# A change to a kernel

A Trainium2 kernel in Tile. Each change is traced through the code before it is run; then its result is given, and at the end why.

## The inputs

From the reference program:

~~~python
D_MODEL = 2048
BATCH = 1
SEQ = 256
DEPTH = 2
N_A_LAYERS = DEPTH // 2
N_B_LAYERS = DEPTH - N_A_LAYERS
EPS = 1e-6
GLA_HEADS = 4
GLA_KEY_DIM = D_MODEL // 2
GLA_VAL_DIM = D_MODEL
GLA_HEAD_K = GLA_KEY_DIM // GLA_HEADS
GLA_HEAD_V = GLA_VAL_DIM // GLA_HEADS
GLA_GATE_RANK = 16
GLA_GATE_NORMALIZER = 16.0
GLA_CHUNK = 64
MOBA_HEADS = 16
MOBA_HEAD_DIM = D_MODEL // MOBA_HEADS
MOBA_BLOCK = 256
MOBA_TOPK = 3
MOBA_Q_CHUNK = 32
REL_BUCKETS = 32
REL_MAX_DISTANCE = 128
FFN_HIDDEN = ((8 * D_MODEL // 3 + 255) // 256) * 256
CONV_WIDTH = 3
kernel_name = "yoco_gla_moba_convffn_t5bias"
_drawn_inputs = setup_inputs
def setup_inputs(seed: int = 0) -> dict:
    key = jax.random.key(seed)
    ks = jax.random.split(key, 21)
    f32 = jnp.float32
    def nrm(k, shape, scale):
        return jax.random.normal(k, shape, f32) * scale
    def gain(k, shape):
        return 1.0 + 0.02 * jax.random.normal(k, shape, f32)
    D, KD, VD, R = D_MODEL, GLA_KEY_DIM, GLA_VAL_DIM, GLA_GATE_RANK
    HD = MOBA_HEADS * MOBA_HEAD_DIM
    F = FFN_HIDDEN
    return {
        "x": nrm(ks[0], (BATCH, SEQ, D), 1.0),
        "gla_norm": gain(ks[1], (N_A_LAYERS, D)),
        "gla_w_in": nrm(ks[2], (N_A_LAYERS, D, 2 * KD + 2 * VD), D ** -0.5),
        "gla_gk_w1": nrm(ks[3], (N_A_LAYERS, D, R), D ** -0.5),
        "gla_gk_w2": nrm(ks[4], (N_A_LAYERS, R, KD), R ** -0.5),
        "gla_gk_b": nrm(ks[5], (N_A_LAYERS, KD), 0.1),
        "gla_o_norm": gain(ks[6], (N_A_LAYERS, GLA_HEAD_V)),
        "gla_w_out": nrm(ks[7], (N_A_LAYERS, VD, D), VD ** -0.5),
        "kv_norm": gain(ks[8], (D,)),
        "kv_w": nrm(ks[9], (D, 2 * HD), D ** -0.5),
        "k_norm_w": gain(ks[10], (MOBA_HEAD_DIM,)),
        "moba_norm": gain(ks[11], (N_B_LAYERS, D)),
        "moba_w_q": nrm(ks[12], (N_B_LAYERS, D, HD), D ** -0.5),
        "moba_q_norm": gain(ks[13], (N_B_LAYERS, MOBA_HEAD_DIM)),
        "moba_w_out": nrm(ks[14], (N_B_LAYERS, HD, D), HD ** -0.5),
        "rel_bias": nrm(ks[15], (REL_BUCKETS, MOBA_HEADS), 0.2),
        "ffn_norm": gain(ks[16], (DEPTH, D)),
        "ffn_w_up": nrm(ks[17], (DEPTH, D, 2 * F), D ** -0.5),
        "ffn_conv_w": nrm(ks[18], (DEPTH, CONV_WIDTH, 2 * F), CONV_WIDTH ** -0.5),
        "ffn_conv_b": nrm(ks[19], (DEPTH, 2 * F), 0.02),
        "ffn_w_down": nrm(ks[20], (DEPTH, F, D), F ** -0.5),
    }
def setup_inputs(seed=0):
    import zlib
    import numpy as np
    out = dict(_drawn_inputs(seed))
    spreads = {}
    factors = {'gla_o_norm': 4.389,
     'kv_norm': 8.0,
     'k_norm_w': 8.0,
     'moba_norm': 8.0,
     'moba_q_norm': 8.0,
     'ffn_norm': 3.051,
     'ffn_conv_b': 3.02,
     'rel_bias': 3.101}
    for name, (base, spread) in spreads.items():
        noise = np.random.default_rng([zlib.crc32(name.encode()), seed]).standard_normal(out[name].shape)
        drawn = base * np.exp(spread * noise) if base else spread * noise
        out[name] = __import__('jax').numpy.asarray(drawn.astype(out[name].dtype))
    for name, factor in factors.items():
        out[name] = (out[name] * factor).astype(out[name].dtype)
    return out
~~~

## The kernel

This version passes the check below.

~~~python
import math
from contextlib import ExitStack, nullcontext
import concourse.bass as bass
import concourse.tile as tile
from concourse import mybir
from concourse._compat import with_exitstack
F32 = mybir.dt.float32
F32R = mybir.dt.float32r
I32 = mybir.dt.int32
AF = mybir.ActivationFunctionType
OP = mybir.AluOpType
AX = mybir.AxisListType
PSUM = bass.MemoryType.PSUM
DRAM = bass.MemoryType.DRAM
D = 2048
S = 256
KT = D // 128
NP = KT // 2
KD = 1024
VD = 2048
GH = 4
HV = VD // GH
MH = 16
F = 5632
FT = F // 128
EPS = 1e-6
NEG = -3.0e38
C_GN, C_KVN, C_MN, C_FN, C_ON, C_KN, C_QN, C_CW = 0, 16, 32, 48, 80, 84, 85, 86
C_CB = C_CW + 2 * 3 * 2 * FT
NC_COLS = C_CB + 2 * 2 * FT
def _order(text):
    return [(int(k.rstrip("+^")), k[len(k.rstrip("+^")):]) for k in text.split()]
EARLY = (1, 3, 5, 7)
ASIDE = (9, 11, 13, 15, 16)
MADE = (9, 11, 13, 17, 15, 16, 19, 12, 14, 10)
FIRST = "0 1+ 2 3^ 4 5+ 7^ 6 9+ 11^ 8 13+ 15^ 10 16+ 17^ 14 19+ 18 12^ 20 21"
ORDERS = [[_order(FIRST), _order("0 2 4 6 1+ 3^ 8 5+ 7^ 10 9+ 11^ 14 13+ 15^ 16+ 18 17^ 19+ 12^ 20 21")],
          [_order(FIRST), _order("0 1+ 3^ 2 5+ 7^ 4 9+ 11^ 6 13+ 15^ 8 16+ 17^ 18 19+ 12^ 14^ 10^ 20 21")]]
def _tail(order):
    return min(3, len(order) - 1 - max(i for i, (_, seven) in enumerate(order) if seven))
class WeightStream:
    AHEAD = 2
    def __init__(self, tc, raw, parts):
        self.tc, self.nc, self.raw, self.parts = tc, tc.nc, raw, parts
        self.chunks, self.halves = [], []
        self.tiles, self.split = {}, {}
        self.n_dma = self.n_split = 0
        self.cuts, self.lead = {}, {}
        self.loads, self.holds, self.between = [], {}, {}
        self.quads, self.slot, self.high = set(), None, None
    def _chunk(self, rows, a, b, *halves, deep=True, slots=False):
        self.halves += [(len(self.chunks), *half, deep) for half in halves]
        self.chunks.append((rows, a, b, slots, len(self.halves) - 1))
    @staticmethod
    def rows(w, g, c0, n=2048):
        return w[g, 128 * c0:128 * (c0 + n)].rearrange("(p c) -> p c", p=128)
    def add(self, w, g, cols, deep):
        for c0 in range(0, cols, 2048):
            n = min(2048, cols - c0)
            self._chunk(self.rows(w, g, c0, n), 0, n, *((o, 1024) for o in range(0, n, 1024)), deep=deep)
    def add_quads(self, w, g, order, parked):
        for i, (_, seven) in enumerate(order):
            rows = self.rows(w, g, 2048 * i)
            self.quads |= {len(self.chunks), len(self.chunks) + bool(seven)}
            if seven:
                self._chunk(rows, 512, 2048, (0, 512), (512, 1024))
                self._chunk(parked[g, i], 0, 2048, (0, 1024), (1024, 1024), slots=seven == "^")
            else:
                self._chunk(rows, 0, 2048, (0, 1024), (1024, 1024))
    def start(self, engine, dst, src):
        d = engine.dma_start(dst, src)
        n = len(self.loads)
        self.loads.append(d.ins)
        if n in self.holds:
            self.tc.add_manual_dep(d.ins, self.loads[self.holds[n]].name,
                                   mybir.DependencyInfo(mybir.DependencyClass.Sync, mybir.DependencyReason.DATA))
        return d
    def queue(self):
        return self.tc.issue_after(self.high.ins) if self.high and self.n_split < 20 else nullcontext()
    def _dma(self, upto):
        while self.n_dma < min(upto, len(self.chunks)):
            rows, a0, b0, slots, _ = self.chunks[self.n_dma]
            if slots:
                t = [self.slot([128, 1024], F32, "sums") for _ in range(2)]
                for i in range(2):
                    self.nc.sync.dma_start(t[i], rows[:, 1024 * i:1024 * i + 1024])
            else:
                t = self.raw.tile([128, 2048], F32, name="wraw")
                for a, b in self.cuts.get(self.n_dma, ((0, b0 - a0),)):
                    self.start(self.nc.sync, t[:, a:b], rows[:, a0 + a:a0 + b])
                    for job in self.lead.get((self.n_dma, a), ()):
                        job()
            self.tiles[self.n_dma] = t
            self.n_dma += 1
    def prefetch(self, i):
        nc = self.nc
        while self.n_split < len(self.halves):
            n = self.n_split
            c, o, width, deep = self.halves[n]
            if n > i + self.AHEAD + deep:
                break
            self._dma(c + 1)
            t = self.tiles[c]
            src = t[o // 1024] if isinstance(t, list) else t[:, o:o + width]
            if deep and n % 4 == 3:
                hi, lo = self.slot([128, 1024], F32R, "whi"), self.slot([128, 1024], F32R, "wlo")
            else:
                hi = self.parts.tile([128, 1024], F32R, name="whi")
                lo = self.parts.tile([128, 1024], F32R, name="wlo")
            for a, b in ((0, 512), (512, 1024)) if n < 4 else ((0, src.shape[1]),):
                with self.queue():
                    self.high = nc.scalar.copy(hi[:, a:b], src[:, a:b])
                for job in self.between.get((n, a), ()):
                    job()
                self.low = nc.vector.tensor_sub(lo[:, a:b], src[:, a:b], hi[:, a:b].bitcast(F32))
            self.split[n] = (hi, lo)
            self.n_split += 1
            if self.chunks[c][-1] == n:
                del self.tiles[c]
                self._dma(c + (6 if c in self.quads else 4))
    def get(self, i, less=0):
        self.prefetch(i - less)
        return self.split.pop(i)
@with_exitstack
def trunk(ctx: ExitStack, tc: tile.TileContext, xT, cst, msk, w1p, w2a, w_k, w_qa, w_v2, w_v, w_g, w_go,
          w_up0, w_dn0, w_kk, w_kv, w_mq, w_mo, w_up1, w_dn1, rel, onehot, out):
    nc = tc.nc
    V, A, T = nc.vector, nc.scalar, nc.tensor
    keep = ctx.enter_context(tc.tile_pool(name="keep", bufs=1))
    big = ctx.enter_context(tc.tile_pool(name="big", bufs=36))
    raw = ctx.enter_context(tc.tile_pool(name="raw", bufs=4))
    parts = ctx.enter_context(tc.tile_pool(name="parts", bufs=3))
    tmp = ctx.enter_context(tc.tile_pool(name="tmp", bufs=6))
    small = ctx.enter_context(tc.tile_pool(name="small", bufs=2))
    acc_ps = ctx.enter_context(tc.tile_pool(name="acc_ps", bufs=3, space=PSUM))
    mis_ps = ctx.enter_context(tc.tile_pool(name="mis_ps", bufs=2, space=PSUM))
    dram = ctx.enter_context(tc.tile_pool(name="dram", bufs=1, space=DRAM))
    def slot(shape, dt, name):
        return big.tile(shape, dt, name=name, tag="slot")
    def temp(name, shape=(128, 2, S), dt=F32):
        return tmp.tile(list(shape), dt, name=name, tag="temp")
    def bank(name, shape):
        return mis_ps.tile(list(shape), F32, name=name, tag="bank")
    ws = WeightStream(tc, raw, parts)
    ahead = [[(g, i) for g, order in enumerate(orders) for i, (_, seven) in enumerate(order) if seven]
             for orders in ORDERS]
    parked = []
    for layer, todo in enumerate(ahead):
        t = dram.tile([len(todo), 128, 2048], F32, name=f"tsum{layer}")
        parked.append({at: t[n] for n, at in enumerate(todo)})
    plan = [(w_v2, 1, 16384), (w_v, 2, 8192), (w_k, 4, 4096), (w_qa, 4, 4096), (w_g, 8, 4096), (w_go, 8, 4096),
            (w_up0, FT, 4096), (w_dn0, 2, None),
            (w_mq, 4, 8192), (w_kk, 4, 8192), (w_kv, 4, 8192), (w_mo, 8, 4096),
            (w_up1, FT, 4096), (w_dn1, 2, None)]
    for w, groups, cols in plan:
        for g in range(groups):
            if cols:
                ws.add(w, g, cols, w in (w_k, w_qa, w_g, w_go, w_up0, w_mo, w_up1))
            else:
                layer = int(w is w_dn1)
                ws.add_quads(w, g, ORDERS[layer][g], parked[layer])
    ws.slot = slot
    hs = [slot([128, 2, 2, S], F32, f"h{p}") for p in range(NP // 2)]
    h = [hs[p // 2][:, p % 2] for p in range(NP)]
    cs = keep.tile([128, NC_COLS], F32, name="cs")
    mk = keep.tile([128, 256], F32, name="mk")
    ones = keep.tile([128, 128], F32R, name="ones")
    one = keep.tile([128, 1], F32, name="one")
    kqw = keep.tile([128, 1], F32, name="kqw")
    mhalf = keep.tile([128, 8], F32, name="mhalf")
    V.memset(ones.bitcast(F32), 1.0)
    idle = slot([128, 512], F32R, "idle")
    nc.gpsimd.memset(idle.bitcast(F32), 0.0)
    junk = bank("junk", (128, 512))
    for _ in range(7):
        T.matmul(junk, ones, idle, start=True, stop=True)
    V.memset(one, 1.0)
    gn = keep.tile([128, KT], F32, name="gn")
    A.dma_start(gn, cst[:, C_GN:C_GN + KT])
    A.preload_act_table_set("natural_log_exp_and_others")
    V.memset(mhalf, -0.5)
    def load_x(p):
        for i in range(2) if p == 0 else (slice(0, 2),):
            ws.start(nc.sync if p else A, h[p][:, i], xT[p].rearrange("a (b c) -> a b c", b=2)[:, i])
    ws.cuts = {0: ((0, 512), (512, 1024), (1024, 1536), (1536, 2048)), 1: ((0, 1024), (1024, 2048)),
               2: ((0, 1024), (1024, 2048))}
    ws.holds = {4: 0, 5: 2, 6: 3, 7: 4, 8: 5, 9: 6, 10: 7, 11: 8, 12: 9, 13: 10, 14: 11, 21: 18, 22: 18, 23: 18, 24: 18}
    for p, at in ((0, (0, 0)), (1, (0, 1024)), (2, (1, 0)), (3, (1, 1024)), (4, (2, 1024)), (5, (3, 0)), (6, (4, 0)),
                  (7, (5, 0))):
        ws.lead.setdefault(at, []).append(lambda p=p: load_x(p))
    w1f = slot([128, KT, 16], F32, "w1f")
    w2s = slot([17, KD], F32, "w2s")
    def load_rest():
        ws.start(nc.sync, w1f.rearrange("a b c -> a (b c)"), w1p)
        ws.start(nc.sync, w2s, w2a)
        ws.start(nc.sync, cs, cst)
        ws.start(nc.sync, mk, msk)
    ws.lead[6, 0] = [load_rest]
    ws._dma(3)
    ident = mk[:, 0:128]
    tri = mk[:, 128:256].bitcast(I32)
    def col(c):
        return gn[:, c - C_GN:c - C_GN + 1] if C_GN <= c < C_GN + KT else cs[:, c:c + 1]
    def make_xw(p, c, name):
        x = slot([128, 2, 2 * S], F32R, name)
        for i in range(2):
            n = col(c + 2 * p + i)
            if p == i == 0 and c == C_GN:
                V.tensor_scalar(x[:, i, :S], h[p][:, i, :], n, None, op0=OP.mult)
            elif c == C_GN:
                with ws.queue():
                    ws.high = A.activation(x[:, i, :S], h[p][:, i, :], AF.Copy, scale=n)
            else:
                A.activation(x[:, i, :S], h[p][:, i, :], AF.Copy, scale=n)
            V.scalar_tensor_tensor(x[:, i, S:], h[p][:, i, :], n, x[:, i, :S].bitcast(F32),
                                   op0=OP.mult, op1=OP.subtract)
        return x
    def add_squares(p, acc):
        if p == 0:
            with ws.queue():
                A.activation(acc, h[p], AF.Square)
        else:
            sq = temp("hsq")
            with ws.queue():
                A.activation(sq, h[p], AF.Square)
            V.tensor_add(acc, acc, sq)
    def rsqrt(dst, src, scale, shape):
        m = temp("rs_m", shape)
        V.tensor_scalar(m, src, scale, EPS, op0=OP.mult, op1=OP.add)
        y = temp("rs_y", shape)
        A.activation(y, m, AF.Ln)
        A.activation(y, y, AF.Exp, scale=-0.5)
        u = temp("rs_u", shape)
        A.activation(u, y, AF.Square)
        V.tensor_mul(u, u, m)
        V.tensor_scalar(u, u, -0.5, 1.5, op0=OP.mult, op1=OP.add)
        V.tensor_mul(dst, y, u)
    def spread_sum(ps, sq):
        halves_ = temp("sum_parts", dt=F32R)
        split(halves_[:, 0], halves_[:, 1], sq)
        for i in range(2):
            T.matmul(ps, ones, halves_[:, i], start=i == 0, stop=i == 1)
    def token_rstd(acc, columns):
        ps = bank("sum_h", (128, S + 2))
        V.tensor_add(acc[:, 0], acc[:, 0], acc[:, 1])
        spread_sum(ps[:, :S], acc[:, 0])
        n = S + 2 if columns else S
        if columns:
            sum_columns(ps[:, S:], acc)
        r = small.tile([128, S + 2], F32, name="rstd_h")
        rsqrt(r[:, :n], ps[:, :n], 1.0 / D, (128, n))
        return r[:, :S], r[:, S:]
    def sum_columns(ps, acc):
        for t in range(2):
            T.matmul(ps[:, t:t + 1], acc[:, 0, 128 * t:128 * t + 128], one, start=True, stop=True)
    def column_rstd(acc):
        ps = bank("sum_h", (128, 2))
        V.tensor_add(acc[:, 0], acc[:, 0], acc[:, 1])
        sum_columns(ps, acc)
        m, r = (small.tile([128, 2], F32, name=n) for n in ("mean_h", "col_h"))
        V.tensor_scalar(m, ps, 1.0 / D, EPS, op0=OP.mult, op1=OP.add)
        nc.gpsimd.tensor_tensor(r, m, mhalf[:, :2], op=OP.pow)
        return r
    cur = [0]
    later = []
    def after(steps, job):
        later.append((cur[0] + steps, job))
    def make_ahead(layer, w, first, every):
        def work(at):
            t = raw.tile([128, 2048], F32, name="wraw")
            b12, b11, b22, b21 = (t[:, 512 * i:512 * i + 512] for i in range(4))
            jobs = [lambda: V.tensor_sub(b22, b22, b12), lambda: V.tensor_sub(b12, b12, b11),
                    lambda: V.tensor_add(b11, b22, b11), lambda: V.tensor_sub(b21, b21, b11)]
            nc.sync.dma_start(t, ws.rows(w, at[0], 2048 * at[1]))
            for i, job in enumerate(jobs):
                after(4 + i, job)
            after(8, lambda: nc.gpsimd.dma_start(parked[layer][at], t))
        for i, at in enumerate(ahead[layer]):
            after(first + every * i, lambda at=at: work(at))
    def step(less=0):
        due = [job for at, job in later if at <= cur[0]]
        later[:] = [(at, job) for at, job in later if at > cur[0]]
        for job in due:
            job()
        halves_ = ws.get(cur[0], less)
        cur[0] += 1
        return halves_
    def gemm(xs, kts):
        ps = acc_ps.tile([128, 2, 512], F32, name="acc")
        for q0 in range(0, kts, 8):
            two = [step(), step(1)]
            tiles_ = [(q0 + 4 * i + k, b, i, k * 256 + b * 128) for i in range(2) for k in range(4) for b in range(2)]
            for kt, b, i, c in tiles_:
                T.matmul(ps[:, b, :], two[i][0][:, c:c + 128], xs(kt), start=kt == 0, stop=False)
            for kt, b, i, c in tiles_:
                T.matmul(ps[:, b, :S], two[i][1][:, c:c + 128], xs(kt)[:, :S], start=False, stop=kt == kts - 1)
        ws.prefetch(cur[0])
        return ps
    def gemm_tok(xs, groups=1):
        out_ = [acc_ps.tile([128, 2, 512], F32, name="acc") for _ in range(groups)]
        for q0 in range(0, KT, 2):
            for ps in out_:
                hi, lo = step()
                for ks in ((0,), (1,)) if cur[0] < 5 and groups > 1 else ((0, 1),):
                    tiles_ = [(q0 + k, t, k * 512) for k in ks for t in range(2)]
                    for x0 in (0, S):
                        for kt, t, c in tiles_:
                            T.matmul(ps[:, t, :], xs(kt)[:, x0 + 128 * t:x0 + 128 * t + 128], hi[:, c:c + 512],
                                     start=kt == 0 and x0 == 0, stop=False)
                    for kt, t, c in tiles_:
                        T.matmul(ps[:, t, :], xs(kt)[:, 128 * t:128 * t + 128], lo[:, c:c + 512],
                                 start=False, stop=kt == KT - 1)
        ws.prefetch(cur[0])
        return out_ if groups > 1 else out_[0]
    def rows(xs):
        return lambda kt: xs[kt // 2][:, kt % 2, :]
    def both(ps, name):
        t = temp(name)
        A.copy(t, ps[:, :, S:])
        V.tensor_add(t, t, ps[:, :, :S])
        return t
    def bc(r):
        return r[:, None, :S].to_broadcast([128, 2, S])
    def residual(ps, p):
        V.tensor_add(h[p], h[p], ps[:, :, S:])
        V.tensor_add(h[p], h[p], ps[:, :, :S])
    def split(dst_hi, dst_lo, src):
        A.copy(dst_hi, src)
        V.tensor_sub(dst_lo, src, dst_hi.bitcast(F32))
    class Norm:
        def __init__(self, c, name, rows=True, columns=False):
            self.c, self.name, self.rows, self.columns, self.xs = c, name, rows, columns, []
            self.acc = keep.tile([128, 2, S], F32, name="acc_sq", tag="acc_sq")
        def operand(self, p):
            self.xs.append(make_xw(p, self.c, self.name))
        def feed(self, p):
            self.operand(p)
            add_squares(p, self.acc)
        def close(self):
            if self.rows:
                self.rstd, self.col = token_rstd(self.acc, self.columns)
            else:
                self.col = column_rstd(self.acc)
    make_ahead(0, w_dn0, 24, 11)
    nrm = Norm(C_GN, "xw", columns=True)
    ws.between = {(0, 0): [lambda: nrm.operand(0)], (1, 512): [lambda: nrm.operand(1)]}
    ws.prefetch(0)
    for p in range(2, NP):
        after(2 * p - 3, lambda p=p: nrm.operand(p))
    for p in range(NP):
        after(8 + p, lambda p=p: add_squares(p, nrm.acc))
    after(17, nrm.close)
    xs = rows(nrm.xs)
    vg0 = [slot([128, 2, 512], F32R, f"vg0{hd}") for hd in range(GH)]
    vg1 = [slot([128, 2, 512], F32, f"vg1{i}") for i in range(2)]
    vg = [(vg0[hd], vg1[hd // 2][:, hd % 2, :]) for hd in range(GH)]
    def v_out(v, ps, n):
        r0, r1 = (n.col[:, t:t + 1] for t in range(2))
        A.activation(v[0][:, 0, :], ps[:, 0, :], AF.Copy, scale=r0)
        V.scalar_tensor_tensor(v[0][:, 1, :], ps[:, 0, :], r0, v[0][:, 0, :].bitcast(F32),
                               op0=OP.mult, op1=OP.subtract)
        A.activation(v[1], ps[:, 1, :], AF.Copy, scale=r1)
    def mix(out_, v, n, ph, pl, p1):
        vh, vl = v[0][:, 0, n:n + 128], v[0][:, 1, n:n + 128]
        T.matmul(out_, vh, ph, start=True, stop=False)
        T.matmul(out_, vh, pl, start=False, stop=False)
        T.matmul(out_, vl, ph, start=False, stop=False)
        T.matmul(out_[:, 128:], v[1][:, n:n + 128], p1, start=False, stop=True)
    w1s = [slot([128, 8, 128], F32R, f"w1s{i}") for i in range(2)]
    w2t = slot([81, KD], F32R, "w2t")
    zst = slot([81, S], F32R, "zst")
    for t in w1s + [w2t, zst]:
        nc.gpsimd.memset(t.bitcast(F32), 0.0)
    smask = slot([128, 2 * S], F32, "smask")
    nc.gpsimd.memset(smask, 1.0)
    nc.gpsimd.memset(smask.rearrange("p (c j) -> p c j", j=64)[:, :, 0:1], 0.0)
    zaug = slot([17, S], F32, "zaug")
    nc.gpsimd.memset(zaug, 1.0)
    la = [slot([128, 2, 2 * S], F32, f"la{i}") for i in range(2)]
    ng = [slot([128, 2, 2 * S], F32, f"ng{i}") for i in range(2)]
    bt = [slot([128, 2, 2 * S], F32, f"bcum{i}") for i in range(2)]
    bcum = [bt[hd // 2][:, hd % 2].rearrange("p (a b) -> p a b", a=2) for hd in range(GH)]
    def gate_rank():
        zps = bank("z", (128, 512))
        for kt in range(KT):
            T.matmul(zps, w1s[kt // 8][:, kt % 8, :], xs(kt), start=kt == 0, stop=kt == KT - 1)
        zt, zl = temp("zt", (16, S)), temp("zl", (16, S))
        A.copy(zt, zps[:16, S:])
        A.copy(zl, zps[32:48, :S])
        V.tensor_add(zt, zt, zl)
        V.tensor_add(zt, zt, zps[:16, :S])
        V.tensor_mul(zaug[:16, :], zt, nrm.rstd[:16, :S])
        A.copy(zst[0:17], zaug)
        A.copy(zst[32:49], zaug)
        V.tensor_sub(zst[64:81], zaug, zst[0:17].bitcast(F32))
    def gate_logits(hd):
        gp = bank("gk", (128, 2, S))
        for i in range(2):
            T.matmul(gp[:, i, :], w2t[:, (2 * hd + i) * 128:(2 * hd + i + 1) * 128], zst,
                     start=True, stop=True)
        gp = gp.rearrange("p a b -> p (a b)")
        A.activation(la[hd // 2][:, hd % 2], gp, AF.Abs)
        A.activation(ng[hd // 2][:, hd % 2], gp, AF.Relu, scale=-1.0 / 16.0)
    def gate_decay():
        for i in range(2):
            A.activation(la[i], la[i], AF.Exp, scale=-1.0)
        for i in range(2):
            A.activation(la[i], la[i], AF.Ln, bias=1.0)
            V.scalar_tensor_tensor(la[i], la[i], -1.0 / 16.0, ng[i], op0=OP.mult, op1=OP.subtract)
        for hd in range(GH):
            V.tensor_tensor_scan(bt[hd // 2][:, hd % 2], smask, la[hd // 2][:, hd % 2], 0.0, OP.mult, OP.add)
    def gate_split():
        for i in range(2):
            split(w1s[i][:, :, :16], w1s[i][:, :, 32:48], w1f[:, 8 * i:8 * i + 8, :])
        A.copy(w2t[0:17], w2s)
        A.copy(w2t[64:81], w2s)
        V.tensor_sub(w2t[32:49], w2s, w2t[0:17].bitcast(F32))
    after(12, gate_split)
    after(19, gate_rank)
    for hd in range(GH):
        after(21 + hd, lambda hd=hd: gate_logits(hd))
    after(26, gate_decay)
    for hd, ps in enumerate(gemm_tok(xs, 2)):
        after(2 * hd + 1, lambda hd=hd, ps=ps: v_out(vg[hd], ps, nrm))
    for hd in (2, 3):
        ps = gemm_tok(xs)
        after(0, lambda hd=hd, ps=ps: v_out(vg[hd], ps, nrm))
    def chunks(t):
        return t.rearrange("p a (c j) -> p a c j", j=64)
    def tiles(t):
        return t.rearrange("p a (c j) -> p a c j", j=128)
    kie, qq, dec = [], [], []
    for hd in range(GH):
        ps = gemm(xs, KT)
        rstd = nrm.rstd
        k = both(ps, "k")
        V.tensor_mul(k, k, bc(rstd))
        b = bcum[hd]
        d = small.tile([128, 2, 4], F32, name="dec", bufs=4)
        last = chunks(b)[:, :, :, 63:64]
        A.activation(d[:, :, :, None], last, AF.Exp)
        ke = slot([128, 2, 2, 2, 128], F32, "kie")
        qk = slot([128, 2, 2 * S], F32, "qq")
        eb = temp("eb")
        A.activation(eb, b, AF.Exp, scale=-1.0)
        V.tensor_mul(ke[:, :, :, 0, :], tiles(k), tiles(eb))
        A.copy(ke[:, :, :, 1, 64:], ke[:, :, :, 0, 64:])
        db = temp("db")
        V.tensor_sub(chunks(db), last.to_broadcast([128, 2, 4, 64]), chunks(b))
        A.activation(db, db, AF.Exp)
        V.tensor_mul(ke[:, :, :, 1, :64], tiles(k)[:, :, :, :64], tiles(db)[:, :, :, :64])
        V.tensor_mul(qk[:, :, 384:448], ke[:, :, 0, 1, :64], d[:, :, 1:2].to_broadcast([128, 2, 64]))
        V.tensor_mul(qk[:, :, 448:512], k[:, :, 64:128], db[:, :, 64:128])
        kie.append(ke)
        qq.append(qk)
        dec.append(d)
    att = slot([128, 2, 512], F32, "att")
    nc.gpsimd.memset(att, 0.0)
    attr = slot([128, 2, 2, S], F32R, "attr")
    rstd_o = slot([128, GH, S], F32, "rstd_o")
    heads = [{} for _ in range(GH)]
    def gla_scores(hd):
        ke, qk = kie[hd], qq[hd]
        sp = bank("sT", (128, 384))
        jobs = [(0, 64, lambda a: ke[:, a, 0, 0, :], 0), (64, 128, lambda a: ke[:, a, 0, 1, :], 64),
                (128, 256, lambda a: qk[:, a, 384:512], 256),
                (256, 320, lambda a: ke[:, a, 1, 0, :], 128), (320, 384, lambda a: ke[:, a, 1, 1, :], 192)]
        for c0, c1, lhs, q0 in jobs:
            for a in range(2):
                T.matmul(sp[:, c0:c1], lhs(a), qk[:, a, q0:q0 + c1 - c0], start=a == 0, stop=a == 1)
        at = att[:, hd % 2, :]
        for c0 in (0, 256):
            V.copy_predicated(at[:, c0:c0 + 128], tri, sp[:, c0:c0 + 128])
        A.copy(at[:, 128:256], sp[:, 128:256])
        split(attr[:, hd % 2, 0], attr[:, hd % 2, 1], at[:, 0:256])
    def gla_values(hd):
        at, v = att[:, hd % 2, :], vg[hd]
        o = slot([128, 4, S], F32, "o")
        sq = slot([128, 4, S], F32, "osq")
        for c in range(2):
            op = bank("oT", (128, 2, S))
            for i in range(2):
                n = (2 * c + i) * 128
                mix(op[:, i, :], v, n, attr[:, hd % 2, 0], attr[:, hd % 2, 1], at[:, 256:384])
            A.copy(o[:, 2 * c:2 * c + 2, :], op)
            A.activation(sq[:, 2 * c:2 * c + 2, :], op, AF.Square)
        V.tensor_add(sq[:, 0:2, :], sq[:, 0:2, :], sq[:, 2:4, :])
        V.tensor_add(sq[:, 0, :], sq[:, 0, :], sq[:, 1, :])
        heads[hd]["o"], heads[hd]["sq"] = o, sq
    def gla_norm(hd):
        sq = heads[hd].pop("sq")
        rp = bank("sum_o", (128, S))
        spread_sum(rp, sq[:, 0, :])
        r = rstd_o[:, hd, :]
        rsqrt(r, rp, 1.0 / HV, (128, S))
        heads[hd]["r"] = r
    for hd in range(GH):
        ps = gemm(xs, KT)
        q = both(ps, "q")
        V.scalar_tensor_tensor(q, q, 1.0 / 16.0, bc(rstd), op0=OP.mult, op1=OP.mult)
        eb = temp("eb")
        A.activation(eb, bcum[hd], AF.Exp)
        qk = qq[hd]
        V.tensor_mul(qk[:, :, :S], q, eb)
        A.copy(qk[:, :, 256:320], qk[:, :, 128:192])
        V.tensor_mul(qk[:, :, 320:384], qk[:, :, 192:256], dec[hd][:, :, 2:3].to_broadcast([128, 2, 64]))
        for lag, job in ((2, gla_scores), (4, gla_values), (6, gla_norm)):
            after(lag, lambda job=job, hd=hd: job(hd))
    go = []
    for hd in range(GH):
        for c in range(2):
            ps = gemm(xs, KT)
            g = both(ps, "g")
            V.tensor_mul(g, g, bc(rstd))
            A.activation(g, g, AF.Silu)
            V.tensor_mul(g, g, bc(heads[hd]["r"]))
            for i in range(2):
                V.scalar_tensor_tensor(g[:, i, :], heads[hd]["o"][:, 2 * c + i, :], col(C_ON + 2 * c + i),
                                       g[:, i, :], op0=OP.mult, op1=OP.mult)
            gx = slot([128, 2, 2 * S], F32R, "go")
            split(gx[:, :, :S], gx[:, :, S:], g)
            go.append(gx)
    def project(xs, kts, norms):
        for p in range(NP):
            ps = gemm(xs, kts)
            residual(ps, p)
            for n in norms:
                n.feed(p)
        for n in norms:
            after(2, n.close)
    combos = {}
    rooms = []
    aside = dram.tile([2, len(ASIDE), 128, 768], F32R, name="aside")
    def room(k, hid_k, kept):
        n = len(combos)
        if n % 4 < 3:
            rooms.append(slot([128, 4, 2, 128], F32R, "comb"))
            combos[k] = [(rooms[-1][:, f, 0], rooms[-1][:, f, 1]) for f in range(3)]
        else:
            combos[k] = [(c[:, 3, 0], c[:, 3, 1]) for c in rooms[-3:]]
        combos[k].append((hid_k[:, 0, 128:S], hid_k[:, 0, S + 128:]) if kept else
                         (rooms[-1][:, 3, 0], rooms[-1][:, 3, 1]))
        return rooms[-1] if n % 4 < 3 else None
    def sums(halves_):
        (a0, a1), (b0, b1) = halves_
        t = temp("comb", (128, 4, 128))
        V.tensor_add(t[:, 0], a1, b1)
        V.tensor_sub(t[:, 1], t[:, 0], a0)
        V.tensor_sub(t[:, 2], a0, a1)
        V.tensor_sub(t[:, 3], b0, t[:, 1])
        return t
    def combine(k, hid_k, halves_, kept=True):
        t = sums(halves_)
        own = room(k, hid_k, kept)
        if own is not None and not kept:
            return split(own[:, :, 0], own[:, :, 1], t)
        if own is not None:
            split(own[:, 0:3, 0], own[:, 0:3, 1], t[:, 0:3])
        else:
            for f in range(3):
                split(*combos[k][f], t[:, f])
        split(*combos[k][3], t[:, 3])
    def put_aside(layer, k, hid_k, halves_):
        t = sums(halves_)
        c = slot([128, 3, 2, 128], F32R, "aside")
        split(c[:, :, 0], c[:, :, 1], t[:, 0:3])
        nc.gpsimd.dma_start(aside[layer, ASIDE.index(k)], c.rearrange("a b c d -> a (b c d)"))
        split(hid_k[:, 0, 128:S], hid_k[:, 0, S + 128:], t[:, 3])
    def take_back(layer, k, hid_k):
        own = room(k, hid_k, True)
        nc.gpsimd.dma_start(own[:, 0:3].rearrange("a b c d -> a (b c d)"), aside[layer, ASIDE.index(k)])
    def combine_parts(k, hid, kept):
        t = temp("whole")
        V.tensor_add(t, hid[k][:, :, :S], hid[k][:, :, S:])
        combine(k, hid[k], [(t[:, i, :128], t[:, i, 128:]) for i in range(2)], kept)
    def ffn(layer, nrm, then):
        xs = rows(nrm.xs)
        hid = []
        combos.clear()
        whole = [None, None]
        cw = C_CW + layer * 3 * 2 * FT
        cb = C_CB + layer * 2 * FT
        for j in range(FT):
            ps = gemm(xs, KT)
            t = both(ps, "up")
            V.tensor_mul(t, t, bc(nrm.rstd))
            au = temp("au")
            for i in range(2):
                n = i * FT + j
                A.activation(au[:, i, :], t[:, i, :], AF.Identity, bias=col(cb + n),
                             scale=col(cw + 2 * 2 * FT + n))
                V.scalar_tensor_tensor(au[:, i, 1:], t[:, i, :S - 1], col(cw + 2 * FT + n), au[:, i, 1:],
                                       op0=OP.mult, op1=OP.add)
                V.scalar_tensor_tensor(au[:, i, 2:], t[:, i, :S - 2], col(cw + n), au[:, i, 2:],
                                       op0=OP.mult, op1=OP.add)
            A.activation(au[:, 0, :], au[:, 0, :], AF.Silu)
            V.tensor_mul(au[:, 0, :], au[:, 0, :], au[:, 1, :])
            if j % 2 == 0:
                hid.append(slot([128, 2, 2 * S], F32R, "hid"))
            split(hid[-1][:, j % 2, :S], hid[-1][:, j % 2, S:], au[:, 0, :])
            whole[j % 2] = (au[:, 0, :128], au[:, 0, 128:])
            if j % 2 and j // 2 in EARLY:
                combine(j // 2, hid[-1], whole)
            if j % 2 and j // 2 in ASIDE:
                put_aside(layer, j // 2, hid[-1], whole)
        then(hid)
    def down(layer, hid, ready, jobs):
        sevens = [{k for k, seven in order if seven} for order in ORDERS[layer]]
        done = set(EARLY)
        for b, order in enumerate(ORDERS[layer]):
            new = [k for k, seven in order if seven and k not in done]
            done |= set(new)
            todo = dict(jobs.get(b, {}))
            new.sort(key=MADE.index)
            for i, k in enumerate(new):
                kept = k in sevens[-1]
                todo.setdefault(i, []).append(
                    (lambda k=k: take_back(layer, k, hid[k])) if k in ASIDE else
                    (lambda k=k, kept=kept: combine_parts(k, hid, kept)))
            low = acc_ps.tile([128, 2, 512], F32, name="acc")
            p = {2: low[:, 0], 3: low[:, 1], 4: bank("p4", (128, 512)), 8: bank("p8", (128, 512))}
            left = dict.fromkeys(range(1, 9), 0)
            for k, seven in order:
                for n in ((1, 5, 7, 6, 4, 3, 2) if seven else (2, 3, 4, 8, 2, 3, 4, 8)):
                    left[n] += 3
            begun = set()
            def prods(*todo):
                w = step()
                for n, _, _ in todo:
                    if n not in p:
                        two = acc_ps.tile([128, 2, 512], F32, name="acc")
                        p.update({n: two[:, 0], {1: 6, 5: 7}[n]: two[:, 1]})
                for xi, wi in ((0, 0), (1, 0), (0, 1)):
                    for n, x, f in todo:
                        left[n] -= 1
                        T.matmul(p[n], x[xi], w[wi][:, 512 * f:512 * f + 512], start=n not in begun, stop=left[n] == 0)
                        begun.add(n)
            def part(k, i, t):
                x = hid[k][:, i, 128 * t:]
                return x[:, :128], x[:, S:S + 128]
            def comb(k, f):
                return combos[k][f]
            last = max(i for i, (k, seven) in enumerate(order) if seven)
            tail = [k for k, _ in order[len(order) - _tail(order):]]
            for i, (k, seven) in enumerate(order[:len(order) - len(tail)]):
                for job in todo.get(i, ()):
                    job()
                if seven:
                    prods((1, part(k, 0, 0), 0))
                    prods((3, comb(k, 3), 0), (2, part(k, 1, 0), 1))
                    prods((6, comb(k, 1), 1), (5, comb(k, 0), 0))
                    prods((7, comb(k, 2), 0), (4, part(k, 1, 1), 1))
                else:
                    for a in range(2):
                        prods(*((n, part(k, a, t), f)
                                for n, t, f in ((2, 0, a), (3, 0, 1 - a), (4, 1, a), (8, 1, 1 - a))))
                if i == last:
                    sums = ready(b, p)
            for f, (n0, n1) in enumerate(((2, 4), (3, 8))):
                for i, k in enumerate(tail):
                    for job in todo.get((f, i), ()):
                        job()
                    prods(*((n, part(k, a, t), a) for a in range(2) for n, t in ((n0, 0), (n1, 1))))
                if f:
                    ws.prefetch(cur[0])
                sums(f, (n0, n1))
    def u_sums(p, r):
        u3 = temp("u3", (128, 512))
        if r is None:
            r = [temp(f"c{i}", (128, 512)) for i in (0, 1)] + [u3, temp("c3", (128, 512))]
            A.copy(r[0], p[1])
            V.tensor_add(r[1], r[0], p[6])
            V.tensor_add(u3, r[1], p[7])
            V.tensor_add(r[1], r[1], p[5])
            V.tensor_add(r[3], u3, p[5])
            return r
        u2 = temp("u2", (128, 512))
        A.copy(u2, p[1])
        V.tensor_add(r[0], r[0], p[1])
        V.tensor_add(u2, u2, p[6])
        V.tensor_add(u3, u2, p[7])
        V.tensor_add(r[2], r[2], u3)
        V.tensor_add(u2, u2, p[5])
        V.tensor_add(u3, u3, p[5])
        V.tensor_add(r[1], r[1], u2)
        V.tensor_add(r[3], r[3], u3)
        return r
    hscr = dram.tile([2, 128, D], F32, name="hscr")
    def turn_h(c, t):
        tp = bank("hT", (128, 512))
        for i in range(4):
            T.transpose(tp[:, 128 * i:128 * i + 128], h[2 * c + i // 2][:, i % 2, 128 * t:128 * t + 128], ident)
        x = temp("hT", (128, 512))
        A.copy(x, tp)
        nc.gpsimd.dma_start(hscr[t, :, 512 * c:512 * c + 512], x)
    def last_down(hid):
        def ready(b, p):
            r = []
            for t in range(2):
                for c in range(2):
                    x = temp("res", (128, 512))
                    nc.gpsimd.dma_start(x, hscr[t, :, 1024 * b + 512 * c:1024 * b + 512 * c + 512])
                    r.append(x)
            u_sums(p, r)
            def end(c, ns):
                for t, n in enumerate(ns):
                    x = r[2 * t + c]
                    V.tensor_add(x, x, p[n])
                    c0 = 1024 * b + 512 * c
                    (A if n == 8 else nc.sync).dma_start(out[t, :, c0:c0 + 512], x)
            return end
        down(1, hid, ready, {})
    hspill = dram.tile([NP, 128, 2 * S], F32, name="hspill")
    def park(p):
        nc.gpsimd.dma_start(hspill[p], h[p].rearrange("a b c -> a (b c)"))
    def first_down(hid, nrm):
        blocks = {}
        def ready(b, p):
            blocks[b] = r = u_sums(p, None)
            def end(c, ns):
                for t, n in enumerate(ns):
                    V.tensor_add(r[2 * t + c], r[2 * t + c], p[n])
            return end
        def back(q, where):
            r = blocks[q // 4]
            tp = where()
            c, i0 = q % 4 // 2, q % 2 * 2
            for i in range(2):
                for t in range(2):
                    T.transpose(tp[:, i, 128 * t:128 * t + 128],
                                r[2 * t + c][:, 128 * (i0 + i):128 * (i0 + i) + 128], ident)
            V.tensor_add(h[q], h[q], tp)
        def load_back(m):
            hs[m] = slot([128, 2, 2, S], F32, "h")
            for q in (2 * m, 2 * m + 1):
                h[q] = hs[m][:, q % 2]
                nc.gpsimd.dma_start(h[q], hspill[q].rearrange("a (b c) -> a b c", b=2))
        pair = []
        def in_acc():
            if not pair:
                two = acc_ps.tile([128, 2, 512], F32, name="acc")
                pair.extend(two[:, i].rearrange("p (a b) -> p a b", a=2) for i in range(2))
            return pair.pop(0)
        jobs = {}
        for i, job, n in ((0, load_back, 0), (0, load_back, 1), (2, back, 0), (2, back, 1), (3, back, 2), (3, back, 3),
                          (4, nrm.feed, 0), (6, nrm.feed, 1), (8, nrm.feed, 2), (10, nrm.feed, 3),
                          (15, load_back, 2), (16, load_back, 3)):
            jobs.setdefault(i, []).append(lambda job=job, n=n: job(n, in_acc) if job is back else job(n))
        down(0, hid, ready, {1: jobs})
        def last_back(q):
            back(q, lambda: bank("hf", (128, 2, S)))
            nrm.feed(q)
        for q in range(4, NP):
            after(q - 3, lambda q=q: last_back(q))
        after(5, nrm.close)
    n_ffn = Norm(C_FN, "xw")
    project(rows(go), KT, [n_ffn])
    for p in range(NP):
        after(6 + 2 * p, lambda p=p: park(p))
    n_q = Norm(C_MN, "xw", rows=False, columns=True)
    ffn(0, n_ffn, lambda hid: first_down(hid, n_q))
    with tc.issue_after(ws.low.ins):
        V.scalar_tensor_tensor(kqw, col(C_KN), 128.0 ** -0.5, col(C_QN), op0=OP.mult, op1=OP.mult)
    bias = []
    def bias_rows():
        oh = slot([32, 384], F32, "oh")
        rl = small.tile([32, MH], F32, name="rl", bufs=1)
        nc.gpsimd.dma_start(oh, onehot)
        nc.gpsimd.dma_start(rl, rel)
        bp = bank("biasrow", (MH, 384))
        T.matmul(bp, rl, oh, start=True, stop=True)
        brow = temp("brow", (MH, 384))
        A.copy(brow, bp)
        V.memset(brow[:, 0:127], NEG)
        bscr = dram.tile([MH, 384], F32, name="bscr")
        nc.gpsimd.dma_start(bscr, brow)
        for g in range(4):
            t = slot([128, 4, S], F32, "bias")
            s = bscr[:]
            nc.gpsimd.dma_start(t, bass.AP(tensor=s.tensor, offset=s.offset + 4 * g * 384,
                                           ap=[[1, 128], [384, 4], [1, S]]))
            bias.append(t)
    def head_norm(ps, name):
        t_, sq = slot([128, 2, 512], F32, name), slot([128, 2, 512], F32, "hsq")
        for t in range(2):
            r = n_q.col[:, t:t + 1]
            A.activation(sq[:, t, :], ps[:, t, :], AF.Square, scale=r)
            A.activation(t_[:, t, :], ps[:, t, :], AF.Copy, scale=r)
        ss = small.tile([128, 8], F32, name="ss")
        V.tensor_reduce(ss, sq.rearrange("p t (h d) -> p (t h) d", d=128), axis=AX.X, op=OP.add)
        V.tensor_scalar(ss, ss, 1.0 / 128, EPS, op0=OP.mult, op1=OP.add)
        rr = small.tile([128, 8], F32, name="rr")
        nc.gpsimd.tensor_tensor(rr, ss, mhalf, op=OP.pow)
        u = t_.rearrange("p t (h d) -> p (t h) d", d=128)
        V.tensor_mul(u, u, rr[:, :, None].to_broadcast([128, 8, 128]))
        return t_
    def features(t_, c, f, scale, c0):
        tp = bank("tr", (128, 2, S))
        for i in range(2):
            for t in range(2):
                T.transpose(tp[:, i, 128 * t:128 * t + 128],
                            t_[:, t, (2 * c + i) * 128:(2 * c + i + 1) * 128], ident)
        whole, halves_ = f[0][:, 2 * c:2 * c + 2, :], f[1][c]
        A.activation(whole, tp[:, :, :128], AF.Copy, scale=scale)
        hi, lo = halves_[:, :, 0, :], halves_[:, :, 1, :]
        A.activation(hi, tp[:, :, c0:], AF.Copy, scale=scale)
        V.scalar_tensor_tensor(lo, tp[:, :, c0:], scale, hi.bitcast(F32), op0=OP.mult, op1=OP.subtract)
    qf, kf, ox = [], [], []
    pts = [None] * MH
    p0s, p1s = [], []
    def softmax(hd):
        (q0, q1), (k0, k1) = qf[hd // 4], kf[hd // 4]
        q1, k1 = q1[hd // 2 % 2][:, hd % 2], k1[hd // 2 % 2][:, hd % 2]
        sp = bank("s", (128, 384))
        T.matmul(sp[:, 0:128], q0[:, hd % 4, :], k0[:, hd % 4, :], start=True, stop=True)
        for i, (a, b) in enumerate(((0, 0), (0, 1), (1, 0))):
            T.matmul(sp[:, 128:384], q1[:, a, :], k1[:, b, :], start=i == 0, stop=i == 2)
        s = temp("s", (128, 384))
        st = small.tile([128, 4], F32, name="st")
        bt = bias[hd // 4][:, hd % 4, :]
        for t, (c0, c1) in enumerate(((0, 128), (128, 384))):
            n = c1 - c0
            rev = bass.AP(tensor=bt.tensor, offset=bt.offset + n - 1, ap=[bt.ap[0], [-1, n]])
            V.tensor_tensor_reduce(s[:, c0:c1], sp[:, c0:c1], rev, -1.0, 3.0e38, OP.add, OP.min,
                                   st[:, t:t + 1])
            A.activation(s[:, c0:c1], s[:, c0:c1], AF.Exp, bias=st[:, t:t + 1], scale=-1.0,
                         accum_out=st[:, 2 + t:3 + t])
        V.reciprocal(st[:, 2:4], st[:, 2:4])
        for t, (c0, c1) in enumerate(((0, 128), (128, 384))):
            V.tensor_scalar(s[:, c0:c1], s[:, c0:c1], st[:, 2 + t:3 + t], None, op0=OP.mult)
        pts[hd] = s
    def turn(hd):
        s = pts[hd]
        tp = bank("pT", (128, 384))
        for c in range(3):
            T.transpose(tp[:, 128 * c:128 * c + 128], s[:, 128 * c:128 * c + 128], ident)
        if hd % 8 == 0:
            p1s.append(slot([128, 8, 128], F32, "p1"))
        if hd % 2 == 0:
            p0s.append(slot([128, 2, 2, S], F32R, "p0"))
        split(p0s[-1][:, hd % 2, 0], p0s[-1][:, hd % 2, 1], tp[:, :256])
        A.copy(p1s[-1][:, hd % 8], tp[:, 256:])
    def values(v, p):
        op = bank("o", (128, 2, S))
        for i in range(2):
            hd = 2 * p + i
            p0 = p0s[p][:, i]
            mix(op[:, i, :], v, (hd % 4) * 128, p0[:, 0], p0[:, 1], p1s[hd // 8][:, hd % 8])
        o = slot([128, 2, 2 * S], F32R, "ox")
        split(o[:, :, :S], o[:, :, S:], op)
        ox.append(o)
    xkv = []
    make_ahead(1, w_dn1, 6, 10)
    after(12, bias_rows)
    for p in range(NP):
        after(26 + p, lambda p=p: xkv.append(make_xw(p, C_KVN, "xkv")))
    xs = rows(n_q.xs)
    for g in range(4):
        ps = gemm_tok(xs)
        t_ = head_norm(ps, "q")
        if g % 2 == 0:
            q8 = slot([128, 8, 128], F32, "q0")
        q1 = slot([128, 4, 2, 128], F32R, "q1")
        f = (q8[:, g % 2 * 4:g % 2 * 4 + 4], (q1[:, 0:2], q1[:, 2:4]))
        qf.append(f)
        for c in range(2):
            after(3 + c, lambda t_=t_, c=c, f=f: features(t_, c, f, 1.0, 128))
    xs = rows(xkv)
    for g in range(4):
        ps = gemm_tok(xs)
        t_ = head_norm(ps, "k")
        if g % 2 == 0:
            k8 = slot([128, 8, 128], F32, "k0")
        f = (k8[:, g % 2 * 4:g % 2 * 4 + 4], [slot([128, 2, 2, S], F32R, f"k1{c}") for c in range(2)])
        kf.append(f)
        for c in range(2):
            after(3 + c, lambda t_=t_, c=c, f=f: features(t_, c, f, kqw, 0))
        for i in range(4):
            after(5 + i, lambda i=i, g=g: softmax(4 * g + i))
            after(7 + i, lambda i=i, g=g: turn(4 * g + i))
    for g in range(4):
        ps = gemm_tok(xs)
        if g % 2 == 0:
            vm1 = slot([128, 2, 512], F32, "vm1")
        v = (slot([128, 2, 512], F32R, "vm0"), vm1[:, g % 2, :])
        v_out(v, ps, n_q)
        for c in range(2):
            after(1 + c, lambda v=v, p=2 * g + c: values(v, p))
    n_ffn = Norm(C_FN + KT, "xw")
    project(rows(ox), KT, [n_ffn])
    for c in range(4):
        for t in range(2):
            after(6 + 2 * (2 * c + t), lambda c=c, t=t: turn_h(c, t))
    ffn(1, n_ffn, last_down)
def _chunks(w):
    import numpy as np
    g, _, n = w.shape
    full = n // 2048 * 2048
    body = w[:, :, :full].reshape(g, 128, full // 2048, 2048).transpose(0, 2, 1, 3).reshape(g, -1)
    return np.ascontiguousarray(np.concatenate([body, w[:, :, full:].reshape(g, -1)], axis=1))
def _groups(w, width):
    k, n = w.shape
    return _chunks(w.reshape(k // 128, 128, n // width, width).transpose(2, 1, 0, 3)
                   .reshape(n // width, 128, -1))
def _both_groups(w):
    k, _ = w.shape
    return _chunks(w.reshape(k // 256, 2, 128, 2, 512).transpose(2, 0, 3, 1, 4).reshape(1, 128, -1))
def _quads(w, orders):
    import numpy as np
    k, n = w.shape
    q = w.reshape(k // 256, 2, 128, n // 1024, 2, 512).transpose(3, 2, 0, 1, 4, 5)
    q = np.stack([q[..., 0, 0, :], q[..., 0, 1, :], q[..., 1, 1, :], q[..., 1, 0, :]], axis=3)
    rows_ = []
    for g, order in enumerate(orders):
        n_tail = _tail(order)
        body = np.concatenate([q[g][:, k][:, [1, 0, 2, 3] if seven else [0, 1, 2, 3]].reshape(128, -1)
                               for k, seven in order[:-n_tail]], axis=1)
        tail = q[g][:, [k for k, _ in order[-n_tail:]]]
        tail = tail[:, :, [0, 3, 1, 2]].reshape(128, n_tail, 2, 2, 512).transpose(0, 2, 1, 3, 4)
        rows_.append(np.concatenate([body, tail.reshape(128, -1)], axis=1))
    return _chunks(np.stack(rows_))
def _pairs(w):
    k, n = w.shape
    j = n // 256
    return _chunks(w.reshape(k // 128, 128, 2, j, 128).transpose(3, 1, 0, 2, 4).reshape(j, 128, -1))
def _buckets():
    import numpy as np
    d = np.arange(256)
    big = 16 + (np.log(np.maximum(d, 1).astype(np.float32) / np.float32(16))
                / np.float32(math.log(8.0)) * np.float32(16)).astype(np.int32)
    b = np.where(d < 16, d, np.minimum(big, 31))
    oh = np.zeros((32, 384), np.float32)
    oh[b, 127 + d] = 1.0
    return oh
def kernel(**inputs):
    import numpy as np
    import concourse.bacc as bacc
    from concourse.bass_utils import run_bass_kernel_spmd
    a = {k: np.asarray(v) for k, v in inputs.items()}
    def cols(v):
        return np.ascontiguousarray(v.reshape(-1, 128).T)
    def slab(t):
        return np.ascontiguousarray(t.reshape(NP, 2, 128, S).transpose(0, 2, 1, 3)).reshape(NP, 128, 2 * S)
    cst = np.concatenate(
        [cols(a["gla_norm"][0]), cols(a["kv_norm"]), cols(a["moba_norm"][0]), cols(a["ffn_norm"][0]),
         cols(a["ffn_norm"][1]), cols(a["gla_o_norm"][0]), cols(a["k_norm_w"]), cols(a["moba_q_norm"][0])]
        + [cols(a["ffn_conv_w"][l]) for l in range(2)] + [cols(a["ffn_conv_b"][l]) for l in range(2)], axis=1)
    win = a["gla_w_in"][0]
    i = np.arange(128)
    msk = np.concatenate([np.eye(128, dtype=np.float32),
                          (i[None, :] >= i[:, None]).astype(np.float32)], axis=1)
    arrays = {
        "xT": slab(np.ascontiguousarray(a["x"][0].T)),
        "cst": np.ascontiguousarray(cst),
        "msk": np.ascontiguousarray(msk),
        "w1p": np.ascontiguousarray(a["gla_gk_w1"][0].reshape(KT, 128, 16).transpose(1, 0, 2)).reshape(128, -1),
        "w2a": np.ascontiguousarray(np.concatenate([a["gla_gk_w2"][0], a["gla_gk_b"]], axis=0)),
        "w_k": _groups(win[:, KD:2 * KD], 256),
        "w_qa": _groups(win[:, :KD], 256),
        "w_v2": _both_groups(win[:, 2 * KD:2 * KD + VD // 2]),
        "w_v": _groups(win[:, 2 * KD + VD // 2:2 * KD + VD], 512),
        "w_g": _groups(win[:, 2 * KD + VD:], 256),
        "w_go": _groups(a["gla_w_out"][0], 256),
        "w_up0": _pairs(a["ffn_w_up"][0]),
        "w_dn0": _quads(a["ffn_w_down"][0], ORDERS[0]),
        "w_kk": _groups(a["kv_w"][:, :D], 512),
        "w_kv": _groups(a["kv_w"][:, D:], 512),
        "w_mq": _groups(a["moba_w_q"][0], 512),
        "w_mo": _groups(a["moba_w_out"][0], 256),
        "w_up1": _pairs(a["ffn_w_up"][1]),
        "w_dn1": _quads(a["ffn_w_down"][1], ORDERS[1]),
        "rel": np.ascontiguousarray(a["rel_bias"]),
        "onehot": _buckets(),
    }
    nc = bacc.Bacc("TRN2", target_bir_lowering=False, num_devices=1, dynamic_dma_scratch_size=2048)
    args = [nc.dram_tensor(n, v.shape, mybir.dt.from_np(v.dtype), kind="ExternalInput").ap()
            for n, v in arrays.items()]
    args.append(nc.dram_tensor("out_0_dram", (2, 128, D), F32, kind="ExternalOutput").ap())
    with tile.TileContext(nc, schedule_with_timeline_sim=True) as tc:
        trunk(tc, *args)
    r = run_bass_kernel_spmd(nc, [arrays], core_ids=[0])
    y = np.asarray(r.results[0]["out_0_dram"])
    return np.ascontiguousarray(y.reshape(1, S, D))
~~~

## The check

Each version is built for the chip and then run in the instruction-level simulator with its race detector on. The run must end, and the outputs must be finite and agree with the reference within bounds. A version can fail by a data race, a semaphore race, a deadlock, NaN or inf, wrong values, a read of memory that it has not written, or a refusal by the build. The simulator fills memory that was never written with NaN and refuses most reads of bytes that still belong to an earlier tile. Tile gives a tile its slot at its first write; tiles of one tag take their slots in the order in which the code first writes them, while other ready work may be reordered; a deadlock over slots is found when the kernel is built.

## Change 1, to the kernel above

~~~diff
--- before.py
+++ after.py
@@ -182,11 +182,11 @@
     def load_x(p):
         for i in range(2) if p == 0 else (slice(0, 2),):
             ws.start(nc.sync if p else A, h[p][:, i], xT[p].rearrange("a (b c) -> a b c", b=2)[:, i])
-    ws.cuts = {0: ((0, 512), (512, 1024), (1024, 1536), (1536, 2048)), 1: ((0, 1024), (1024, 2048)),
-               2: ((0, 1024), (1024, 2048))}
-    ws.holds = {4: 0, 5: 2, 6: 3, 7: 4, 8: 5, 9: 6, 10: 7, 11: 8, 12: 9, 13: 10, 14: 11, 21: 18, 22: 18, 23: 18, 24: 18}
-    for p, at in ((0, (0, 0)), (1, (0, 1024)), (2, (1, 0)), (3, (1, 1024)), (4, (2, 1024)), (5, (3, 0)), (6, (4, 0)),
-                  (7, (5, 0))):
+    ws.cuts = {0: ((0, 512), (512, 1024), (1024, 1536), (1536, 2048)), **dict.fromkeys(range(1, 5), ((0, 1024), (1024, 2048)))}
+    ws.holds = {4: 0, 5: 1, 6: 3, 7: 4, 8: 6, 9: 6, 10: 7, 11: 8, 12: 9, 13: 10, 14: 11, 15: 12, 16: 13, 17: 14, 18: 15,
+                19: 16, 20: 17, 21: 17, 22: 18, 23: 19, 24: 19, 25: 19, 26: 19}
+    for p, at in ((0, (0, 0)), (1, (0, 1024)), (2, (1, 1024)), (3, (2, 1024)), (4, (3, 1024)), (5, (4, 1024)),
+                  (6, (5, 0)), (7, (6, 0))):
         ws.lead.setdefault(at, []).append(lambda p=p: load_x(p))
     w1f = slot([128, KT, 16], F32, "w1f")
     w2s = slot([17, KD], F32, "w2s")
~~~

### Trace

1. The diff, in order.
 - `ws.cuts`: chunks 0, 1 and 2 keep their cuts, and chunks 3 and 4 become two 1024-column DMAs into a `wraw` tile (pool `raw`, 4 slots).
 - `ws.holds`: new pairs of load indices, now up to key 26.
 - The `(p, at)` loop: `load_x(2)` moves to (1,1024), 3 to (2,1024), 4 to (3,1024), 5 to (4,1024), 6 to (5,0), 7 to (6,0). These write `h[p]`, the halves of `hs[p//2]`, in pool `big`.

2. Cuts. The first chunks come from `w_v2`, 16384 columns, so chunks 0 to 7 are each 2048 wide with a0=0 and b0=2048. The pieces (0,1024) and (1024,2048) cover [128, 2048] fully. Both halves that `prefetch` reads, `t[:, o:o+width]` with o=0 and 1024, are written.

3. Load numbering, from `n = len(self.loads)`.
 - Chunk 0, first cut, is load 0, and `load_x(0)` gives 1 and 2 on the scalar queue. The next cuts are 3 and 4, x1 is 5, and the last cut is 6.
 - Chunk 1 is 7 and 8, x2 is 9. Chunk 2 is 10 and 11, x3 is 12. Chunk 3 is 13 and 14, x4 is 15. Chunk 4 is 16 and 17, x5 is 18.
 - Chunk 5 has no cut, so it is 19 at key (5,0), and x6 is 20. Chunk 6 is 21, with key (6,0).

4. Can the holds form a cycle or index a missing load? First 4→0, 5→1; middle 13→10, 15→12; last 26→19. Every target is smaller than its key and is already in `self.loads`. The DMAs on sync are traced in this same order, and loads 1 and 2 on the scalar queue carry no hold. The edges point backwards only. The fifth `wraw` tile waits for chunk 0's splits, which need loads among 0 to 6, all earlier, so no cycle arises there.

5. Are the moved x loads traced before their readers? `ws.prefetch(0)` splits halves 0 to 2 and reaches `_dma(4)` after half 1, so x0 to x4 are traced. Operand 2 runs at step 1 and operand 3 at step 3.
 - Half 3 is split at step 1 and brings chunk 4 with x5; operand 5 is at step 7.
 - Half 5 is split at step 3 and brings chunk 5 with x6; operand 6 is at step 9.
 - Half 7 is split at step 5 and brings chunk 6; `gate_split` is at 12 and operand 7 at 11.
 The timing suffices for each job that is really registered under its key.

6. Is every job registered? The loop runs `ws.lead.setdefault(at, []).append(lambda p=p: load_x(p))`. For p=7 this leaves `lead[6,0] = [load_x(7)]`. A few lines later stands the unchanged line `ws.lead[6, 0] = [load_rest]`. It is an assignment, not an append, and runs before `ws._dma(3)`. In the old code (6,0) was used by no x load, since p=7 sat at (5,0). Now the list with `load_x(7)` is thrown away. When chunk 6 is issued, load 21, only `load_rest` runs, giving `w1f`, `w2s`, `cs` and `mk` as loads 22 to 25.

7. Does the table agree? The new holds give 19 as the target for 23 to 26, four entries that match `load_rest` only if x7 were load 22. In fact x7 has no number, so `w1f` takes 22 and chunk 7 takes 26. Those holds still point backwards, so this shift alone is harmless.

8. Who else writes `h[7]` before its first read? `h[7]` is `hs[3][:, 1]`. `load_x(6)` writes only `hs[3][:, 0]`. `residual` and `load_back` touch it much later. At step 11 `nrm.operand(7)` calls `make_xw(7, C_GN, "xw")`, which runs `A.activation(x[:, i, :S], h[p][:, i, :], AF.Copy, scale=n)` over `h[7]`, [128, 2, 256], 2 KiB per partition. `V.scalar_tensor_tensor` reads it as well, and `add_squares(7, nrm.acc)` follows at step 15. The slot was obtained by `hs[3]` through the x6 write, but this half has never been written. No writer exists on any schedule.

9. Consequence. The bytes hold the NaN fill, and would pass through `xs(14)` and `xs(15)` into every projection and through `acc` into `rstd`. The origin is the unwritten read itself.

10. Weighing: cuts, holds and issue timing close. The lost `load_x(7)` is certain and independent of order. The forecast is a read of never-written memory at the operand of p=7; NaN in the results would be the later sign of the same fault.

Verdict before the run: it reads memory that it has not written, or goes out of bounds (chance of passing: 2 in 100).

### Result

The version read memory that it had not written, or went out of bounds.

~~~text
RuntimeError: Attempt to read data for sbuf tensor h3_86 (id: 9) accessed memory that's uninitialized
~~~

## Trying a fix

Steps 6 and 8 found this fault: the message's `h3_86` (id 9) is the tile `h3`, that is `hs[3]`, whose half `h[7]` lost its load when `ws.lead[6, 0] = [load_rest]` replaced the list. Both jobs must stay under that key, `load_x(7)` first.

~~~diff
--- before.py
+++ after.py
@@ -196,5 +196,5 @@
         ws.start(nc.sync, cs, cst)
         ws.start(nc.sync, mk, msk)
-    ws.lead[6, 0] = [load_rest]
+    ws.lead.setdefault((6, 0), []).append(load_rest)
     ws._dma(3)
     ident = mk[:, 0:128]
~~~

Chunk 6 is load 21, so x7 becomes 22 and `load_rest` gives 23 to 26, as the holds table expects; every hold still points backwards. Chunk 6 is issued at step 5, before operand 7 at step 11 and `gate_split` at step 12. No tile is added. The remaining risk is a scheduling or semaphore fault that the early stop hid, which seems small. Chance of passing: 93 in 100.

The patched version passed the check.

The pass confirms that registering both jobs under `(6, 0)` cures the fault: x7 is now really loaded, as load 22. The patch gives up nothing of the change; its cuts, holds and moved loads all stand, with no extra order added. The run does not show what any single hold does by itself, and the patched version was not run on a chip.

## Why change 1 failed

The rule that decides the case comes from the check: most reads of bytes never written are refused, as this one was. Before the change the same plain assignment was harmless, because p=7 sat at `(5, 0)` and nothing else used `(6, 0)`.

The message does not name the instruction that read the tile; that it is the `A.activation` of `make_xw` is likely, by the code's order. A chip would be harmed too (not run): by the code, no load of x for p=7 exists, so leftover SBUF bytes would enter the projections and the squares sum.

The trace in hindsight. The forecast was right. Step 6 decided it, and step 8 followed the loss to the half of the tile without a writer. Step 7's observation that four entries with target 19 fit `load_rest` at 23 to 26 agrees with the patched version, where x7 becomes 22 and chunk 7 becomes 27. The doubts in steps 2, 4 and 5 over cuts, holds and load timing are settled for the simulator by the patched version, which keeps all three and changes only the registration.

To carry over. When a change moves a job to another key of a callback table such as `ws.lead`, check every later write to that key: a plain assignment after an append drops the job, and the tile half it was to load then has no writer before its first read.
